# A change to a kernel

A Trainium2 kernel in Tile. Each change is traced through the code before it is run; then its result is given, and at the end why.

## The inputs

From the reference program:

~~~python
D_MODEL = 2048
BATCH = 1
SEQ = 256
DEPTH = 2
N_MIXERS = 2
N_SSD_LAYERS = (DEPTH + 1) // 2
N_DSA_LAYERS = DEPTH // 2
DN_ALPHA = (2.0 * DEPTH) ** 0.25
DN_BETA = (8.0 * DEPTH) ** -0.25
LN_EPS = 1e-5
RMS_EPS = 1e-6
SSD_EXPAND = 2
SSD_D_INNER = SSD_EXPAND * D_MODEL
SSD_HEAD_DIM = 64
SSD_N_HEADS = SSD_D_INNER // SSD_HEAD_DIM
SSD_N_GROUPS = 8
SSD_HEADS_PER_GROUP = SSD_N_HEADS // SSD_N_GROUPS
SSD_D_STATE = 128
SSD_D_CONV = 4
SSD_CHUNK = 256
SSD_CONV_DIM = SSD_D_INNER + 2 * SSD_N_GROUPS * SSD_D_STATE
SSD_IN_DIM = SSD_D_INNER + SSD_CONV_DIM + SSD_N_HEADS
SSD_NORM_GROUP = SSD_D_INNER // SSD_N_GROUPS
DSA_N_HEADS = 32
DSA_HEAD_DIM = 128
DSA_WIDTH = DSA_N_HEADS * DSA_HEAD_DIM
DSA_Q_RANK = 512
DSA_KV_RANK = 256
IDX_N_HEADS = 16
IDX_HEAD_DIM = 64
IDX_TOPK = 256
Q_BLOCK = 128
DSA_IN_DIM = DSA_Q_RANK + DSA_KV_RANK + IDX_HEAD_DIM + IDX_N_HEADS + DSA_WIDTH
kernel_name = 'hybrid_ssd_dsa_deepnorm'
~~~

The reference program's inputs, by name, type and shape:

~~~text
x: float32 [1, 256, 2048]
ssd_w_in: float32 [1, 2048, 10304]
ssd_conv_w: float32 [1, 4, 6144]
ssd_conv_b: float32 [1, 6144]
ssd_dt_bias: float32 [1, 64]
ssd_a_log: float32 [1, 64]
ssd_d_skip: float32 [1, 64]
ssd_norm_g: float32 [1, 4096]
ssd_w_out: float32 [1, 4096, 2048]
dsa_w_in: float32 [1, 2048, 4944]
dsa_q_norm_g: float32 [1, 512]
dsa_kv_norm_g: float32 [1, 256]
dsa_w_uq: float32 [1, 512, 4096]
dsa_w_uk: float32 [1, 32, 256, 128]
dsa_w_uv: float32 [1, 32, 256, 128]
dsa_w_idx_q: float32 [1, 512, 1024]
dsa_w_out: float32 [1, 4096, 2048]
ln_g: float32 [2, 2048]
ln_b: float32 [2, 2048]
~~~

## The kernel

This version passes the check below. Parts that the changes do not touch are left out, as marked.

~~~python
import math
from contextlib import ExitStack
import concourse.bass as bass
import concourse.tile as tile
from concourse import mybir
from concourse.masks import make_identity
from concourse._compat import with_exitstack
F32 = mybir.dt.float32
F32R = mybir.dt.float32r
I32 = mybir.dt.int32
AF = mybir.ActivationFunctionType
ALU = mybir.AluOpType
PSUM = bass.MemoryType.PSUM
P = 128
T = 256
D = 2048
KT = D // P
NG = 8
NH1 = 64
NH2 = 32
NIX = 16
ALPHA = 4.0 ** 0.25
LN_EPS = 1e-5
RMS_EPS = 1e-6
ATT_SCALE = 128.0 ** -0.5
BIG = 1.5e38
GONE = -3.4e38
MAGIC = 1597463007.0
# ... lines 29 to 32 left out
PC_CONV = 0
PC_NORM = 240
PC_SKIP = 272
PC_LNG = 304
PC_LNB = 320
PC_QG = 336
PC_KVG = 340
PC_N = 342
RAW = 3
SPLIT = 4
EARLY = 4
class Unit:
    def __init__(self, src, width, pe):
        self.src, self.width, self.pe = src, width, pe
class Stream:
    def __init__(self, nc, wraw, whi, wlo):
        self.nc, self.wraw, self.whi, self.wlo = nc, wraw, whi, wlo
        self.units, self.starts, self.active = [], {}, []
        self.raws, self.parts = {}, {}
        self.pos = self.ready = 0
        self.limit = 1 << 30
    def add(self, src, width, pe):
        self.units.append(Unit(src, width, pe))
        return len(self.units) - 1
    def side(self, i, gen):
        self.starts.setdefault(i, []).append(gen)
    def load(self, i):
        if i < len(self.units):
            u = self.units[i]
            r = self.wraw.tile([P, 1024], F32, tag="raw", name=f"raw{i}")
            self.nc.sync.dma_start(r[:, :u.width], u.src)
            self.raws[i] = r
    def convert(self, i, eng):
        if i < len(self.units):
            w = self.units[i].width
            r = self.raws.pop(i)
            h = self.whi.tile([P, 1024], F32R, tag="hi", name=f"hi{i}")
            l = self.wlo.tile([P, 1024], F32R, tag="lo", name=f"lo{i}")
            self.nc.scalar.activation(h[:, :w], r[:, :w], AF.Copy)
            eng.tensor_sub(l[:, :w], r[:, :w], h[:, :w].bitcast(F32))
            self.parts[i] = (h, l)
        self.load(i + RAW)
    def convert_to(self, end, eng=None):
        while self.ready < min(end, self.limit):
            self.convert(self.ready, eng or self.nc.vector)
            self.ready += 1
    def run(self, end):
        while self.pos < end:
            i = self.pos
            self.convert_to(i + SPLIT)
            self.units[i].pe(*self.parts.pop(i))
            self.active += [fn(*a) for fn, *a in self.starts.pop(i, [])]
            self.active = [g for g in self.active if next(g, self) is not self]
            self.pos += 1
    def drain(self):
        for g in self.active:
            for _ in g:
                pass
        self.active = []
@with_exitstack
def trunk_kernel(ctx: ExitStack, tc: tile.TileContext, x, xt, w1, wdt, dtp, prm, wo1,
# ... lines 94 to 96 left out
    cpool = ctx.enter_context(tc.tile_pool(name="cpool", bufs=1))
    big = ctx.enter_context(tc.tile_pool(name="big", bufs=1))
    wraw = ctx.enter_context(tc.tile_pool(name="wraw", bufs=RAW))
    whi = ctx.enter_context(tc.tile_pool(name="whi", bufs=SPLIT))
    wlo = ctx.enter_context(tc.tile_pool(name="wlo", bufs=SPLIT))
    dram = ctx.enter_context(tc.tile_pool(name="dram", bufs=1, space=bass.MemoryType.DRAM))
    p_acc = ctx.enter_context(tc.tile_pool(name="p_acc", bufs=3, space=PSUM))
    p_y = ctx.enter_context(tc.tile_pool(name="p_y", bufs=2, space=PSUM))
    p_m = ctx.enter_context(tc.tile_pool(name="p_m", bufs=2, space=PSUM))
    p_s = ctx.enter_context(tc.tile_pool(name="p_s", bufs=1, space=PSUM))
    st = Stream(nc, wraw, whi, wlo)
    v = nc.vector
    def acc_tile(name):
        return p_acc.tile([P, 512], F32, tag="acc", name=name)
    def y_tile(name):
        return p_y.tile([P, 512], F32, tag="y", name=name)
    def m_tile(name):
        return p_m.tile([P, 512], F32, tag="m", name=name)
    def s_tile(name):
        return p_s.tile([P, 512], F32, tag="s", name=name)
    xT = big.tile([P, KT, 2 * T], F32R, tag="A", name="xT")
    scr = big.tile([P, 8192], F32, tag="C", name="scr")
    xr = scr[:, 0:4096].rearrange("p (k t) -> p k t", k=KT)
    w_dt = scr[:, 4096:5120].rearrange("p (k c) -> p k c", k=KT)
    par = cpool.tile([P, PC_N], F32, tag="par", name="par")
    dtb = cpool.tile([NH1, 2], F32, tag="dtb", name="dtb")
    nc.sync.dma_start(xr[:, 0:2, :], xt[:, 0:2, :])
    nc.gpsimd.dma_start(w_dt, wdt)
    nc.sync.dma_start(xr[:, 2:6, :], xt[:, 2:6, :])
    nc.gpsimd.dma_start(xr[:, 6:11, :], xt[:, 6:11, :])
    nc.sync.dma_start(xr[:, 11:16, :], xt[:, 11:16, :])
    nc.gpsimd.dma_start(dtb, dtp)
    nc.gpsimd.dma_start(par, prm)
    ident = cpool.tile([P, P], F32, tag="ident", name="ident")
    make_identity(nc, ident)
    cmask = cpool.tile([P, 384], F32, tag="cmask", name="cmask")
    nc.gpsimd.memset(cmask, 1.0)
    for a, w in ((0, 256), (256, 128)):
        nc.gpsimd.affine_select(out=cmask[:, a:a + w], in_=cmask[:, a:a + w], pattern=[[1, w]],
                                compare_op=ALU.is_ge, fill=0.0, base=0, channel_multiplier=-1)
    sel = cpool.tile([P, 2, 64], F32, tag="sel", name="sel")
    nc.gpsimd.memset(sel, 0.0)
    rowsel = cpool.tile([P, 2, P], F32, tag="rowsel", name="rowsel")
    nc.gpsimd.memset(rowsel, 1.0)
    rstdz = [cpool.tile([P, T], F32, tag=f"rstdz{k}", name=f"rstdz{k}") for k in range(2)]
    for k in range(2):
        nc.gpsimd.memset(sel[:, k, k:k + 1], 1.0 / 512.0)
        nc.gpsimd.affine_select(out=rowsel[:, k, :], in_=rowsel[:, k, :], pattern=[[0, P]],
                                compare_op=ALU.is_equal, fill=0.0, base=-k, channel_multiplier=1)
        nc.gpsimd.memset(rstdz[k], 0.0)
    convh = cpool.tile([P, 240], F32, tag="convh", name="convh")
    yg = [big.tile([P, KT, 2 * T], F32R, tag="B", name="yg0"), None]
    def rsqrt(pool, dst, val, n, w, tag):
        t = pool.tile([n, w], F32, tag=tag, name=tag)
        v.tensor_scalar(t.bitcast(I32), val.bitcast(I32), 1, None, op0=ALU.logical_shift_right)
        v.tensor_scalar(dst.bitcast(I32), t.bitcast(I32), -1, MAGIC, op0=ALU.mult, op1=ALU.add)
        for k in range(3):
            v.tensor_mul(t, dst, dst)
            v.scalar_tensor_tensor(t, t, -0.5, val, op0=ALU.mult, op1=ALU.mult)
            v.scalar_tensor_tensor(dst, t, 1.5, dst, op0=ALU.add, op1=ALU.mult)
            yield
    def rsqrt1(dst, val, t):
        v.tensor_scalar(t.bitcast(I32), val.bitcast(I32), 1, None, op0=ALU.logical_shift_right)
        v.tensor_scalar(dst.bitcast(I32), t.bitcast(I32), -1, MAGIC1, op0=ALU.mult, op1=ALU.add)
        for a in (A0, A1, A2):
            v.tensor_scalar(t, dst, dst, val, op0=ALU.mult, op1=ALU.mult)
            v.scalar_tensor_tensor(dst, t, -3.0 * a * a, dst, op0=ALU.add, op1=ALU.mult)
    def now(gen):
        for _ in gen:
            pass
    ssd = ExitStack()
    sp1 = ssd.enter_context(tc.tile_pool(name="sp1", bufs=1))
    sp2 = ssd.enter_context(tc.tile_pool(name="sp2", bufs=2))
    sp3 = ssd.enter_context(tc.tile_pool(name="sp3", bufs=3))
    acs_d = dram.tile([NH1, T], F32, tag="acs_d", name="acs_d")
    dtk = sp1.tile([P, 2, NH1], F32, tag="dtk", name="dtk")
    ask = sp1.tile([P, 2, NH1], F32, tag="ask", name="ask")
    p_dt = y_tile("p_dt")
    def small(k, n=T):
        return scr[0:NH1, 5120 + T * k:5120 + T * k + n]
    def dt_steps():
        x0, e, s, z, q, dtT, acs = (small(k) for k in range(7))
        an = small(7, 1)
        nc.scalar.activation(x0, p_dt[0:NH1, 0:T], AF.Identity, bias=dtb[:, 0:1])
        nc.scalar.activation(an, dtb[:, 1:2], AF.Exp)
        v.scalar_tensor_tensor(e, x0, -1.0, x0, op0=ALU.mult, op1=ALU.min)
        v.tensor_scalar_mul(an, an, -1.0)
        nc.scalar.activation(e, e, AF.Exp)
        v.tensor_scalar_add(s, e, 2.0)
        v.reciprocal(z, s)
# ... lines 187 to 195 left out
        yield
        v.scalar_tensor_tensor(q, q, 1.0, s, op0=ALU.add, op1=ALU.mult)
        v.tensor_scalar_max(x0, x0, 0.0)
        v.scalar_tensor_tensor(dtT, q, 2.0, x0, op0=ALU.mult, op1=ALU.add)
        v.tensor_scalar_mul(x0, dtT, an)
        v.tensor_tensor_scan(acs, x0, x0, 0.0, ALU.add, ALU.bypass)
        nc.gpsimd.dma_start(acs_d, acs)
        yield
        yield
        pt = m_tile("p_dtt")
        for k, src in enumerate((dtT, acs)):
            for h in range(2):
                o = k * 128 + h * 64
                nc.tensor.transpose(pt[:, o:o + 64], src[:, h * P:(h + 1) * P],
                                    ident[0:NH1, 0:NH1])
        yield
        v.tensor_copy(dtk.rearrange("p a b -> p (a b)"), pt[:, 0:128])
        v.tensor_copy(ask.rearrange("p a b -> p (a b)"), pt[:, 128:256])
        yield
        yg[1] = big.tile([P, KT, 2 * T], F32R, tag="C", name="yg1")
        yield
    def stream_w(half, cell, name):
        def pe(h, l):
            if half == 0:
                cell["ps"] = acc_tile(name)
            ps, src = cell["ps"][:, 0:T], cell["x"][0]
            for k in range(8):
                kt = half * 8 + k
                hk, lk = h[:, k * P:(k + 1) * P], l[:, k * P:(k + 1) * P]
                xh, xl = src[:, kt, 0:T], src[:, kt, T:2 * T]
                nc.tensor.matmul(ps, hk, xh, start=(kt == 0), stop=False)
                nc.tensor.matmul(ps, hk, xl, start=False, stop=False)
                nc.tensor.matmul(ps, lk, xh, start=False, stop=(kt == 15))
        return pe
    G = [dict() for _ in range(NG)]
    MS = {}
    def conv_steps(g, kind, ci, cc, cell):
        ps = cell["ps"]
        acc = sp3.tile([P, T], F32, tag="cacc", name=f"ca{cc}")
        rw = sp3.tile([P, T], F32, tag="craw", name=f"cr{cc}")
        def w(k):
            return convh[:, cc * 5 + k:cc * 5 + k + 1]
        nc.scalar.activation(acc, ps[:, 0:T], AF.Identity, scale=w(3), bias=w(4))
        nc.scalar.activation(rw, ps[:, 0:T], AF.Copy)
        yield
        for k in (2, 1, 0):
            d = 3 - k
            v.scalar_tensor_tensor(acc[:, d:], rw[:, :T - d], w(k), acc[:, d:],
                                   op0=ALU.mult, op1=ALU.add)
        yield
        nc.scalar.activation(rw, acc, AF.Tanh)
        yield
        if kind == "x":
            dst = sp2.tile([P, T], F32, tag="xs", name=f"xs{g}_{ci}", bufs=13)
        else:
            dst = sp1.tile([P, T], F32, tag=kind, name=f"{kind}{g}")
        v.scalar_tensor_tensor(dst, rw, 1.0, acc, op0=ALU.add, op1=ALU.mult)
        G[g][(kind, ci)] = dst
        yield
    def z_steps(g, ci, cell):
        ps = cell["ps"]
        th = sp3.tile([P, T], F32, tag="craw", name=f"zt{g}_{ci}")
        nc.scalar.activation(th, ps[:, 0:T], AF.Tanh, scale=0.5)
        yield
        zs = sp2.tile([P, T], F32, tag="zs", name=f"zs{g}_{ci}", bufs=4)
        v.scalar_tensor_tensor(zs, th, 1.0, ps[:, 0:T], op0=ALU.add, op1=ALU.mult)
        G[g][("z", ci)] = zs
        yield
    def cb_steps(g):
        pm = m_tile(f"cb{g}")
        b, c = G[g][("B", 0)], G[g][("C", 0)]
        nc.tensor.matmul(pm[:, 0:256], b[:, 0:P], c, start=True, stop=True)
        nc.tensor.matmul(pm[:, 256:384], b[:, P:T], c[:, P:T], start=True, stop=True)
        yield
        cm = sp2.tile([P, 384], F32, tag="cbm", name=f"cbm{g}")
        v.tensor_mul(cm, pm[:, 0:384], cmask)
        G[g]["cbm"] = cm
        yield
    def abc_steps(g, c):
        h = g * 8 + 2 * c
        a = sp3.tile([P, 2, T], F32, tag="abc", name=f"abc{h}")
        nc.gpsimd.dma_start(a, acs_d[h:h + 2, :].rearrange("(o h) t -> o h t", o=1)
                            .broadcast_to([P, 2, T]))
        G[g][("abc", c)] = a
        yield
    def m_steps(g, c):
        a = G[g].pop(("abc", c))
        es = []
        for k in range(2):
            hh = g * 8 + 2 * c + k
            e = sp3.tile([P, 384], F32, tag="E", name=f"E{hh}")
            v.tensor_scalar(e[:, 0:256], a[:, k, :], ask[:, 0, hh:hh + 1], 0.0,
                            op0=ALU.subtract, op1=ALU.min)
            v.tensor_scalar(e[:, 256:384], a[:, k, P:T], ask[:, 1, hh:hh + 1], 0.0,
                            op0=ALU.subtract, op1=ALU.min)
            es.append(e)
        yield
        for e in es:
            nc.scalar.activation(e, e, AF.Exp)
        yield
        ms = []
        for k, e in enumerate(es):
            hh = g * 8 + 2 * c + k
            m = sp2.tile([P, 384], F32, tag="M", name=f"M{hh}", bufs=4)
            cm = G[g]["cbm"]
            for s, a, b in ((0, 0, 256), (1, 256, 384)):
                v.scalar_tensor_tensor(m[:, a:b], e[:, a:b], dtk[:, s, hh:hh + 1], cm[:, a:b],
                                       op0=ALU.mult, op1=ALU.mult)
            ms.append(m)
        G[g][("M", c)] = ms
        yield
    def xst_steps(g, half):
        xsT = sp3.tile([P, 2, 2, P], F32, tag="xsT", name=f"xsT{g}_{half}")
        pm = m_tile(f"pxs{g}_{half}")
        for c in (0, 1):
            for s in (0, 1):
                o = (2 * c + s) * P
                nc.tensor.transpose(pm[:, o:o + P],
                                    G[g][("x", 2 * half + c)][:, s * P:(s + 1) * P], ident)
        yield
        nc.scalar.activation(xsT.rearrange("p c s k -> p (c s k)"), pm, AF.Copy)
        G[g][("xsT", half)] = xsT
        yield
    def y_steps(g, c):
        ms = G[g].pop(("M", c))
        py = y_tile(f"y{g}_{c}")
        xsT = G[g][("xsT", c // 2)]
        for s in (0, 1):
            ws = slice(s * 256, 256 + s * 128)
            for k in (0, 1):
                ks = slice(64 * k, 64 * k + 64)
                nc.tensor.matmul(py[ks, s * P:T], xsT[:, c % 2, s, ks], ms[k][:, ws],
                                 start=(s == 0), stop=(s == 1), skip_group_check=True)
        yield
        vt = G[g][("x", c)]
        j = PC_SKIP + g * 4 + c
        v.scalar_tensor_tensor(vt, vt, par[:, j:j + 1], py[:, 0:T], op0=ALU.mult, op1=ALU.add)
        v.tensor_mul(vt, vt, G[g].pop(("z", c)))
        yield
        sq = sp1.tile([P, T], F32, tag="sq", name=f"sq{g}_{c}")
        nc.scalar.activation(sq, vt, AF.Square)
        yield
        yield
        b, k = divmod(g, 2)
        if k == 0 and c == 0:
            MS[b] = s_tile(f"ms{b}")
        nc.tensor.matmul(MS[b][0:64, 0:T], sel[:, k, :], sq,
                         start=(k == 0 and c == 0), stop=(k == 1 and c == 3))
        yield
    def norm_steps(b):
        rs = rstdz[b % 2]
        ms = sp1.tile([2, T], F32, tag="msv", name=f"msv{b}")
        v.tensor_scalar_add(ms, MS[b][0:2, 0:T], 4.0 * RMS_EPS)
        yield from rsqrt(sp1, rs[0:2, :], ms, 2, T, "rq")
        yield
        yield
        pr = m_tile(f"rb{b}")
        for k in (0, 1):
            nc.tensor.matmul(pr[:, k * T:(k + 1) * T], rowsel[:, k, :], rs, start=True, stop=True)
        yield
        rb = sp1.tile([P, 512], F32, tag="rb", name=f"rbs{b}")
        nc.scalar.activation(rb, pr, AF.Copy)
        yield
        fts = {}
        for c in range(10):
            if c > 1:
                cc = 8 * b + c - 2
                dst = yg[cc // 16][:, cc % 16, :]
                v.tensor_sub(dst[:, T:2 * T], fts.pop(c - 2), dst[:, 0:T].bitcast(F32))
            if 0 < c < 9:
                cc = 8 * b + c - 1
                nc.scalar.activation(yg[cc // 16][:, cc % 16, 0:T], fts[c - 1], AF.Copy)
            if c < 8:
                g, cc = 2 * b + c // 4, 8 * b + c
                ft = fts[c] = sp3.tile([P, T], F32, tag="yf", name=f"yf{cc}")
                v.scalar_tensor_tensor(ft, G[g].pop(("x", c % 4)),
                                       par[:, PC_NORM + cc:PC_NORM + cc + 1],
                                       rb[:, (c // 4) * T:(c // 4 + 1) * T],
                                       op0=ALU.mult, op1=ALU.mult)
            yield
    xcell = [xT]
    for g in range(NG):
        for kind, n in (("B", 1), ("C", 1), ("x", 4), ("z", 4)):
            for ci in range(n):
                cell = {"x": xcell}
                for half in range(2):
                    k = len(st.units)
                    i = st.add(w1[k], 1024, stream_w(half, cell, f"acc{k}"))
                if kind == "z":
                    st.side(i, (z_steps, g, ci, cell))
                else:
                    cc = {"x": g * 4 + ci, "B": 32 + g, "C": 40 + g}[kind]
                    st.side(i, (conv_steps, g, kind, ci, cc, cell))
    n_ssd = len(st.units)
    def out_proj(arr, act, name, evac, lead, tail):
        cells = [{} for _ in range(4)]
        def mm(n, kb, h, l, half):
            ps = cells[n]["ps"][half]
            for k in range(2):
                kk = kb * 2 + k
                a = act[kk // 16][:, kk % 16, :]
                ah = a[:, half * P:(half + 1) * P]
                al = a[:, T + half * P:T + (half + 1) * P]
                hs, ls = h[:, k * 512:(k + 1) * 512], l[:, k * 512:(k + 1) * 512]
                nc.tensor.matmul(ps, ah, hs, start=(kk == 0), stop=False)
                nc.tensor.matmul(ps, ah, ls, start=False, stop=False)
                nc.tensor.matmul(ps, al, hs, start=False, stop=(kk == 31))
        held = []
        def unit(n, kb):
            def pe(h, l):
                if kb == 0:
                    mk = (acc_tile, y_tile)[n % 2]
                    cells[n]["ps"] = [mk(f"{name}{n}_{j}") for j in range(2)]
                mm(n, kb, h, l, 0)
                if n == 3 and kb >= 12:
                    held.append((n, kb, h, l))
                    if kb == 15:
                        tail(cells[n], held, mm)
                else:
                    mm(n, kb, h, l, 1)
            i = st.add(arr[n * 16 + kb], 1024, pe)
            if kb == 15 and n < 3:
                for half in range(2):
                    st.side(i, (evac, n, half, cells[n]))
        for n in (0, 1):
            for kb in range(lead):
                unit(n, kb)
        for n in (0, 1):
            for kb in range(lead, 16):
                unit(n, kb)
        for n in (2, 3):
            for kb in range(16):
                unit(n, kb)
    L = {}
    def residual(n, half, cell):
        cs = slice(n * 512, (n + 1) * 512)
        rr = L["r"][:, half, cs]
        v.scalar_tensor_tensor(rr, L["x"][:, half, cs], ALPHA, cell["ps"][half],
                               op0=ALU.mult, op1=ALU.add)
        v.bn_stats(L["st"][:, half, n, :], rr)
        yield
    out_proj(wo1, yg, "o1_", residual, 12, lambda *a: L["tail1"](*a))
    n_o1 = len(st.units)
    st.limit = n_o1
    st.side(0, (dt_steps,))
    for g in range(NG):
        u = 20 * g
        gap = 5 if g < 7 else 2
        st.side(u + 9, (cb_steps, g))
        st.side(u + 13, (xst_steps, g, 0))
        st.side(u + 18, (xst_steps, g, 1))
        for c in range(4):
            st.side(max(u + 5 + gap * c, 9 + c), (abc_steps, g, c))
            st.side(u + 13 + gap * c, (m_steps, g, c))
            st.side(u + 18 + max(gap * c, 2 * c), (y_steps, g, c))
        if g % 2:
            st.side(u + 18 + gap * 3 + 6, (norm_steps, g // 2))
    for i in range(RAW):
        st.load(i)
    for a, b in ((0, 2), (2, 6), (6, 11), (11, 16)):
        nc.scalar.activation(xT[:, a:b, 0:T], xr[:, a:b, :], AF.Copy)
        v.tensor_sub(xT[:, a:b, T:2 * T], xr[:, a:b, :], xT[:, a:b, 0:T].bitcast(F32))
    for kt in range(KT):
        nc.tensor.matmul(p_dt[0:NH1, 0:T], w_dt[:, kt, :], xr[:, kt, :],
                         start=(kt == 0), stop=(kt == KT - 1))
    v.tensor_scalar_mul(convh, par[:, PC_CONV:PC_CONV + 240], 0.5)
    st.run(n_ssd + 27)
    ssd.close()
    d1 = ctx.enter_context(tc.tile_pool(name="d1", bufs=1))
    d2 = ctx.enter_context(tc.tile_pool(name="d2", bufs=2))
    rx = big.tile([P, 4, D], F32, tag="A", name="rx")
    L["r"], L["x"] = rx[:, 0:2, :], rx[:, 2:4, :]
    L["st"] = d1.tile([P, 2, 4, 6], F32, tag="st", name="st1")
    for n in range(2):
        cs = slice(n * 1024, (n + 1) * 1024)
        nc.gpsimd.dma_start(L["x"][:, :, cs], x[:, cs].rearrange("(h p) c -> p h c", p=P))
    x1_d = dram.tile([P, 2, D], F32, tag="x1_d", name="x1_d")
    def ln_stats(half):
        mv, rs, ve, t = (d1.tile([P, k], F32, tag=f"{t}{half}", name=f"{t}{half}")
                         for t, k in (("mv", 2), ("rs", 1), ("ve", 1), ("t", 1)))
        v.bn_aggr(mv, L["st"][:, half].rearrange("p a b -> p (a b)"))
        v.tensor_scalar_add(ve, mv[:, 1:2], LN_EPS)
        rsqrt1(rs, ve, t)
        return mv, rs
    X1 = []
    def stream_tok(kb, width, cell, name, held=None):
        def mm(kb, h, l, half):
            ps = cell["ps"][half][:, 0:width]
            for k in range(2):
                kt = kb * 2 + k
                ah = X1[0][:, kt, half * P:(half + 1) * P]
                al = X1[0][:, kt, T + half * P:T + (half + 1) * P]
                hs, ls = h[:, k * width:(k + 1) * width], l[:, k * width:(k + 1) * width]
                nc.tensor.matmul(ps, ah, hs, start=(kt == 0), stop=False)
                nc.tensor.matmul(ps, ah, ls, start=False, stop=False)
                nc.tensor.matmul(ps, al, hs, start=False, stop=(kt == 15))
        def pe(h, l):
            if kb == 0:
                cell["ps"] = [acc_tile(f"{name}{j}") for j in range(2)]
            mm(kb, h, l, 0)
            if held is None:
                mm(kb, h, l, 1)
                return
            held.append((kb, h, l))
            if len(held) == EARLY:
                L["second_half"](0)
                for a in held:
                    mm(*a, 1)
                L["second_half"](1)
        return pe
    GT = {}
    def gate_steps(h, cell):
        ps = cell["ps"]
        th = d2.tile([P, T], F32, tag="og", name=f"gth{h}", bufs=3)
        nc.scalar.activation(th, ps[:, 0:T], AF.Tanh, scale=0.5)
        yield
        g = d2.tile([P, T], F32, tag="gate", name=f"gate{h}", bufs=12)
        v.scalar_tensor_tensor(g, th, 1.0, ps[:, 0:T], op0=ALU.add, op1=ALU.mult)
        GT[h] = g
        yield
    def add_gate(h):
        cell = {"x": xcell}
        for half in range(2):
            i = st.add(wg[h * 2 + half], 1024, stream_w(half, cell, f"g{h}"))
        st.side(i, (gate_steps, h, cell))
    A = {}
    def lat_norm(cell, width, g0, nt, name, dst):
        bs = d1.tile([P, 2, 6], F32, tag=name + "b", name=name + "b")
        mv = d1.tile([P, 2, 2], F32, tag=name + "m", name=name + "m")
        ss = d1.tile([P, 2], F32, tag=name + "s", name=name + "s")
        rs = d1.tile([P, 2], F32, tag=name + "r", name=name + "r")
        ps, tok, dst = cell["ps"], A[name], A[dst]
        for half in range(2):
            nc.scalar.activation(tok[:, half, :], ps[half][:, 0:tok.shape[2]], AF.Copy)
            v.bn_stats(bs[:, half], ps[half][:, 0:width])
        yield
        for half in range(2):
            v.bn_aggr(mv[:, half, :], bs[:, half])
        v.tensor_mul(ss, mv[:, :, 0], mv[:, :, 0])
        v.scalar_tensor_tensor(ss, ss, RMS_EPS, mv[:, :, 1], op0=ALU.add, op1=ALU.add)
        now(rsqrt(d1, rs, ss, P, 2, "sq"))
        for half in range(2):
            v.tensor_scalar_mul(tok[:, half, 0:width], tok[:, half, 0:width], rs[:, half:half + 1])
        yield
        yield
        for q in range(nt // 2):
            pm = m_tile(f"{name}t{q}")
            for k in range(2):
                for half in range(2):
                    o = k * T + half * P
                    c = (2 * q + k) * P
                    nc.tensor.transpose(pm[:, o:o + P], tok[:, half, c:c + P], ident)
            yield
            for k in range(2):
                kt = 2 * q + k
                gs = par[:, g0 + kt:g0 + kt + 1]
                hi, lo = dst[:, kt, 0:T], dst[:, kt, T:2 * T]
                nc.scalar.activation(hi, pm[:, k * T:(k + 1) * T], AF.Copy, scale=gs)
                v.scalar_tensor_tensor(lo, pm[:, k * T:(k + 1) * T], gs, hi.bitcast(F32),
                                       op0=ALU.mult, op1=ALU.subtract)
# ... lines 556 to 564 left out
        pm = m_tile("kdt")
        for half in range(2):
# ... lines 567 to 583 left out
    for _ in range(3):
        add_gate(next(gates))
    def idx_pe(q, cell):
        def pe(h, l):
            cell["ps"] = acc_tile(f"ix{q}")
            for k in range(2):
                ps = cell["ps"][:, k * T:(k + 1) * T]
                for kt in range(4):
                    o = (k * 4 + kt) * P
                    nc.tensor.matmul(ps, h[:, o:o + P], cqT[:, kt, 0:T], start=(kt == 0), stop=False)
                    nc.tensor.matmul(ps, h[:, o:o + P], cqT[:, kt, T:2 * T], start=False, stop=False)
                    nc.tensor.matmul(ps, l[:, o:o + P], cqT[:, kt, 0:T], start=False, stop=(kt == 3))
        return pe
    def idx_steps(q, cell):
# ... lines 598 to 604 left out
        for k in range(2):
# ... lines 606 to 613 left out
            nc.scalar.activation(ra, pa, AF.Relu)
            nc.scalar.activation(rb, pb[:, 0:T], AF.Relu)
            for j in range(2):
                hd = 2 * c + j
                v.scalar_tensor_tensor(sc[:, 128:384], ra[:, j * T:(j + 1) * T],
                                       wi[:, 1, hd:hd + 1], sc[:, 128:384],
                                       op0=ALU.mult, op1=ALU.add)
                v.scalar_tensor_tensor(sc[:, 0:128], rb[:, j * P:(j + 1) * P],
                                       wi[:, 0, hd:hd + 1], sc[:, 0:128],
                                       op0=ALU.mult, op1=ALU.add)
        yield
    def top_steps():
        sc = A["sc"]
        for k in range(8):
            for j, (a, b) in enumerate(((0, 128), (128, 384))):
                m8 = d2.tile([P, 8], F32, tag=f"m8{j}", name=f"m8_{k}_{j}")
                v.max(m8, sc[:, a:b])
                v.match_replace(sc[:, a:b], m8, sc[:, a:b], GONE)
            if k % 2:
                yield
        v.tensor_scalar(mb, sc, -3.2e38, -BIG, op0=ALU.is_gt, op1=ALU.mult)
        v.tensor_add(mb, mb, A["cb"])
        yield
    for q in range(4):
        cell = {}
        i = st.add(wix[q], 1024, idx_pe(q, cell))
        st.side(i, (idx_steps, q, cell))
    st.side(i + 5, (top_steps,))
    for _ in range(3):
        add_gate(next(gates))
    PR = {}
    def pair_a(p):
        def pe(h, l):
            pk, pv = acc_tile(f"k{p}"), acc_tile(f"v{p}")
            for k in range(2):
                ps = pk[:, k * T:(k + 1) * T]
                for ct in range(2):
                    o = ct * 256 + k * P
                    nc.tensor.matmul(ps, h[:, o:o + P], ckvT[:, ct, 0:T], start=(ct == 0), stop=False)
                    nc.tensor.matmul(ps, h[:, o:o + P], ckvT[:, ct, T:2 * T], start=False, stop=False)
                    nc.tensor.matmul(ps, l[:, o:o + P], ckvT[:, ct, 0:T], start=False, stop=(ct == 1))
            for s in range(2):
                ps = pv[:, s * T:(s + 1) * T]
                for ct in range(2):
                    o = 512 + ct * 256
                    ch = ckvT[:, ct, s * P:(s + 1) * P]
                    cl = ckvT[:, ct, T + s * P:T + (s + 1) * P]
                    nc.tensor.matmul(ps, ch, h[:, o:o + T], start=(ct == 0), stop=False)
                    nc.tensor.matmul(ps, ch, l[:, o:o + T], start=False, stop=False)
                    nc.tensor.matmul(ps, cl, h[:, o:o + T], start=False, stop=(ct == 1))
            PR[p] = {"pk": pk, "pv": pv}
        return pe
    def pair_b(p):
        def pe(h, l):
            pq = acc_tile(f"q{p}")
            for k in range(2):
                ps = pq[:, k * T:(k + 1) * T]
                for kt in range(4):
                    o = (k * 4 + kt) * P
                    nc.tensor.matmul(ps, h[:, o:o + P], cqT[:, kt, 0:T], start=(kt == 0), stop=False)
                    nc.tensor.matmul(ps, h[:, o:o + P], cqT[:, kt, T:2 * T], start=False, stop=False)
                    nc.tensor.matmul(ps, l[:, o:o + P], cqT[:, kt, 0:T], start=False, stop=(kt == 3))
            PR[p]["pq"] = pq
        return pe
    def evac_steps(p, names):
        for nm in names:
            t = d2.tile([P, 2, T], F32, tag="h" + nm, name=f"h{nm}{p}", bufs=3)
            nc.scalar.activation(t.rearrange("p a b -> p (a b)"), PR[p]["p" + nm], AF.Copy)
            PR[p][nm] = t
        yield
    def head_steps(h):
# ... lines 685 to 690 left out
        lg = d2.tile([P, 384], F32, tag="lg", name=f"lgs{h}")
        mx = d2.tile([P, 2], F32, tag="mx", name=f"mx{h}")
        sm = d2.tile([P, 2], F32, tag="sm", name=f"sm{h}")
        rn = d2.tile([P, 2], F32, tag="rn", name=f"rn{h}")
# ... lines 695 to 710 left out
        pt = m_tile(f"pt{h}")
# ... lines 712 to 714 left out
        prT = d2.tile([P, 384], F32, tag="prT", name=f"prT{h}")
# ... lines 716 to 719 left out
        nc.tensor.matmul(po[:, 0:T], vv[:, 0, k * P:(k + 1) * P], prT[:, 0:256],
                         start=True, stop=False)
        nc.tensor.matmul(po[:, P:T], vv[:, 1, k * P:(k + 1) * P], prT[:, 256:384],
                         start=False, stop=True)
        yield
        og = d2.tile([P, T], F32, tag="og", name=f"og{h}", bufs=3)
        v.tensor_mul(og, po[:, 0:T], GT.pop(h))
        if h == 0:
            OG.append(big.tile([P, KT, 2 * T], F32R, tag="A", name="og0"))
        if h == 16:
            OG.append(big.tile([P, KT, 2 * T], F32R, tag="C", name="og1"))
        dst = OG[h // 16][:, h % 16, :]
        yield
        nc.scalar.activation(dst[:, 0:T], og, AF.Copy)
        yield
        v.tensor_sub(dst[:, T:2 * T], og, dst[:, 0:T].bitcast(F32))
        yield
    OG = []
    left = NH2 - 6
    for p in range(NH2 // 2):
        src = wab[2 * p]
        i = st.add(wab[2 * p], 1024, pair_a(p))
        st.side(i, (evac_steps, p, ("k", "v")))
        i = st.add(wab[2 * p + 1], 1024, pair_b(p))
        st.side(i, (evac_steps, p, ("q",)))
        st.side(i + 2, (head_steps, 2 * p))
        st.side(i + 5, (head_steps, 2 * p + 1))
        n = (left * (p + 1)) // 16 - (left * p) // 16
        for _ in range(n):
            add_gate(next(gates))
    n_heads = len(st.units)
    def residual2(n, half, cell):
        cs = slice(n * 512, (n + 1) * 512)
        rr = L["r"][:, half, cs]
        v.scalar_tensor_tensor(rr, rr, ALPHA, cell["ps"][half], op0=ALU.mult, op1=ALU.add)
        v.bn_stats(L["st"][:, half, n, :], rr)
        yield
    out_proj(wo2, OG, "o2_", residual2, 13, lambda *a: L["tail2"](*a))
    pts = {}
    def normed(half):
        mv, rs = ln_stats(half)
        for n in range(4):
            s = L["r"][:, half, n * 512:(n + 1) * 512]
            v.tensor_scalar(s, s, mv[:, 0:1], rs, op0=ALU.subtract, op1=ALU.mult)
    def turn(half, q):
        pts[half, q] = pm = (m_tile, m_tile, s_tile, y_tile)[q](f"x1t{half}{q}")
        for j in range(4):
            kt = 4 * q + j
            nc.tensor.transpose(pm[:, j * P:(j + 1) * P], L["r"][:, half, kt * P:(kt + 1) * P],
                                ident)
    def put(half, q):
        t = d2.tile([P, 4, P], F32, tag="hv", name=f"x1f{half}{q}", bufs=3)
        for j in range(4):
            kt = 4 * q + j
            gs, bs = (par[:, c + kt:c + kt + 1] for c in (PC_LNG, PC_LNB))
            nc.scalar.activation(t[:, j, :], pts[half, q][:, j * P:(j + 1) * P], AF.Identity,
                                 scale=gs, bias=bs)
        hi, lo = (X1[0][:, 4 * q:4 * q + 4, o + half * P:o + (half + 1) * P] for o in (0, T))
        v.tensor_copy(hi, t)
        v.tensor_sub(lo, t, hi.bitcast(F32))
    def tail1(cell, held, mm):
        now(residual(3, 0, cell))
        normed(0)
        X1.append(big.tile([P, KT, 2 * T], F32R, tag="B", name="x1T"))
# ... lines 784 to 791 left out
        st.limit = n_o1 + EARLY
# ... lines 793 to 802 left out
    def second_half(k):
        if k == 0:
            for q in range(4):
                turn(1, q)
        for q in range(2 * k, 2 * k + 2):
            put(1, q)
        st.limit = 1 << 30
    L.update(tail1=tail1, second_half=second_half)
    st.run(n_o1)
    st.drain()
    sC = big.tile([P, 8192], F32, tag="C", name="sC")
    o = [0]
    def area(*shape):
        n = math.prod(shape)
        t = sC[:, o[0]:o[0] + n]
        o[0] += n
        if len(shape) == 2:
            t = t.rearrange("p (a b) -> p a b", a=shape[0])
        elif len(shape) == 3:
            t = t.rearrange("p (a b c) -> p a b c", a=shape[0], b=shape[1])
        return t
# ... lines 824 to 826 left out
    ckvT = d1.tile([P, 2, 2 * T], F32R, tag="ckvT", name="ckvT")
    cqT = d1.tile([P, 4, 2 * T], F32R, tag="cqT", name="cqT")
    A.update(ckvT=ckvT, cqT=cqT)
    mb = d1.tile([P, 384], F32, tag="mb", name="mb")
# ... lines 831 to 833 left out
        nc.gpsimd.affine_select(out=A["cb"][:, a:a + w], in_=A["cb"][:, a:a + w],
                                pattern=[[-1, w]], compare_op=ALU.is_ge, fill=-BIG, base=b,
                                channel_multiplier=1)
    nc.gpsimd.tensor_copy(A["sc"], A["cb"])
    st.run(n_o1 + EARLY)
    for n in range(4):
        cs = slice(n * 512, (n + 1) * 512)
        gb = [d2.tile([P, 512], F32, tag=t, name=f"gb{n}_{t}", bufs=3) for t in ("hk", "hq")]
        for k in range(2):
            nc.gpsimd.dma_start(gb[k], lnr[k:k + 1, cs].broadcast_to([P, 512]))
        for half in range(2):
# ... lines 845 to 848 left out
    def last(cell, held, mm):
        def stats(half):
            now(residual2(3, half, cell))
            mv, rs = ln_stats(half)
            nm = d1.tile([P, 1], F32, tag=f"nm{half}", name=f"nm{half}")
            v.scalar_tensor_tensor(nm, mv[:, 0:1], -1.0, rs, op0=ALU.mult, op1=ALU.mult)
            return mv, rs, nm
        def finish(half, n, on_v, mv, rs, nm):
            cs = slice(n * 512, (n + 1) * 512)
            s = L["r"][:, half, cs]
            if on_v:
                v.scalar_tensor_tensor(s, s, mv[:, 0:1], gbf[:, 0, cs],
                                       op0=ALU.subtract, op1=ALU.mult)
                v.scalar_tensor_tensor(s, s, rs, gbf[:, 1, cs], op0=ALU.mult, op1=ALU.add)
            else:
                nc.scalar.activation(s, s, AF.Identity, scale=rs, bias=nm)
                nc.gpsimd.tensor_mul(s, s, gbf[:, 0, cs])
                nc.gpsimd.tensor_add(s, s, gbf[:, 1, cs])
            nc.sync.dma_start(out[half * P:(half + 1) * P, cs], s)
        s0 = stats(0)
        finish(0, 0, False, *s0)
        finish(0, 1, False, *s0)
        finish(0, 2, True, *s0)
        for a in held:
            mm(*a, 1)
        s1 = stats(1)
        finish(0, 3, True, *s0)
        finish(1, 0, False, *s1)
        for n in (1, 2, 3):
            finish(1, n, True, *s1)
    L["tail2"] = last
    st.run(n_heads)
    fin = big.tile([P, 4, D], F32, tag="B", name="fin")
    L["r"], gbf = fin[:, 0:2, :], fin[:, 2:4, :]
    nc.gpsimd.dma_start(fin[:, 0:2, :], x1_d)
    nc.gpsimd.dma_start(gbf, lnr[2:4, :].rearrange("(o h) t -> o h t", o=1).broadcast_to([P, 2, D]))
    st.run(len(st.units))
    st.drain()
def _arrays(i):
    import numpy as np
    def blocks(w, cols):
        k, n = w.shape
        w = w.reshape(k // 256, 2, P, n // cols, cols).transpose(3, 0, 2, 1, 4)
        return w.reshape(-1, P, 2 * cols)
    def columns(w):
        n = w.shape[1]
        return w.reshape(2, 8, P, n // P, P).transpose(3, 0, 2, 1, 4).reshape(-1, P, 1024)
    def chan(a):
        a = a.reshape((-1, P) + a.shape[1:])
        return np.swapaxes(a, 0, 1).reshape(P, -1)
# ... lines 899 to 911 left out
    def pairs(w, nk):
        return w.reshape(nk, P, 16, 256).transpose(2, 1, 0, 3)
# ... lines 914 to 933 left out
def kernel(**inputs):
# ... lines 935 to 941 left out
    for name, a in _arrays({k: _np.asarray(a) for k, a in inputs.items()}).items():
        a = _np.ascontiguousarray(a)
        arrays[f"in_{name}_dram"] = a
        args.append(nc.dram_tensor(f"in_{name}_dram", a.shape, _mybir.dt.from_np(a.dtype), kind="ExternalInput").ap())
    args.append(nc.dram_tensor("out_0_dram", (T, D), _mybir.dt.float32, kind="ExternalOutput").ap())
# ... lines 947 to 951 left out
~~~

## The check

Each version is built for the chip and then run in the instruction-level simulator with its race detector on. The run must end, and the outputs must be finite and agree with the reference within bounds. A version can fail by a data race, a semaphore race, a deadlock, NaN or inf, wrong values, a read of memory that it has not written, or a refusal by the build. The simulator fills memory that was never written with NaN and refuses most reads of bytes that still belong to an earlier tile. Tile gives a tile its slot at its first write; tiles of one tag take their slots in the order in which the code first writes them, while other ready work may be reordered; a deadlock over slots is found when the kernel is built.

## Change 1, to the kernel above

~~~diff
--- before.py
+++ after.py
@@ -40,6 +40,8 @@
 PC_N = 342
 RAW = 3
 SPLIT = 4
+DT_AT = 2
+ON_ACT = 1
 EARLY = 4
 class Unit:
     def __init__(self, src, width, pe):
@@ -120,11 +122,6 @@
     w_dt = scr[:, 4096:5120].rearrange("p (k c) -> p k c", k=KT)
     par = cpool.tile([P, PC_N], F32, tag="par", name="par")
     dtb = cpool.tile([NH1, 2], F32, tag="dtb", name="dtb")
-    nc.sync.dma_start(xr[:, 0:2, :], xt[:, 0:2, :])
-    nc.gpsimd.dma_start(w_dt, wdt)
-    nc.sync.dma_start(xr[:, 2:6, :], xt[:, 2:6, :])
-    nc.gpsimd.dma_start(xr[:, 6:11, :], xt[:, 6:11, :])
-    nc.sync.dma_start(xr[:, 11:16, :], xt[:, 11:16, :])
     nc.gpsimd.dma_start(dtb, dtp)
     nc.gpsimd.dma_start(par, prm)
     ident = cpool.tile([P, P], F32, tag="ident", name="ident")
@@ -136,14 +133,8 @@
                                 compare_op=ALU.is_ge, fill=0.0, base=0, channel_multiplier=-1)
     sel = cpool.tile([P, 2, 64], F32, tag="sel", name="sel")
     nc.gpsimd.memset(sel, 0.0)
-    rowsel = cpool.tile([P, 2, P], F32, tag="rowsel", name="rowsel")
-    nc.gpsimd.memset(rowsel, 1.0)
-    rstdz = [cpool.tile([P, T], F32, tag=f"rstdz{k}", name=f"rstdz{k}") for k in range(2)]
     for k in range(2):
         nc.gpsimd.memset(sel[:, k, k:k + 1], 1.0 / 512.0)
-        nc.gpsimd.affine_select(out=rowsel[:, k, :], in_=rowsel[:, k, :], pattern=[[0, P]],
-                                compare_op=ALU.is_equal, fill=0.0, base=-k, channel_multiplier=1)
-        nc.gpsimd.memset(rstdz[k], 0.0)
     convh = cpool.tile([P, 240], F32, tag="convh", name="convh")
     yg = [big.tile([P, KT, 2 * T], F32R, tag="B", name="yg0"), None]
     def rsqrt(pool, dst, val, n, w, tag):
@@ -154,7 +145,6 @@
             v.tensor_mul(t, dst, dst)
             v.scalar_tensor_tensor(t, t, -0.5, val, op0=ALU.mult, op1=ALU.mult)
             v.scalar_tensor_tensor(dst, t, 1.5, dst, op0=ALU.add, op1=ALU.mult)
-            yield
     def rsqrt1(dst, val, t):
         v.tensor_scalar(t.bitcast(I32), val.bitcast(I32), 1, None, op0=ALU.logical_shift_right)
         v.tensor_scalar(dst.bitcast(I32), t.bitcast(I32), -1, MAGIC1, op0=ALU.mult, op1=ALU.add)
@@ -214,19 +204,23 @@
         yield
         yg[1] = big.tile([P, KT, 2 * T], F32R, tag="C", name="yg1")
         yield
+    def mm3(ps, hk, lk, both, first, last):
+        nc.tensor.matmul(ps, hk, both, start=first, stop=False, skip_group_check=True)
+        nc.tensor.matmul(ps[:, 0:T], lk, both[:, 0:T], start=False, stop=last,
+                         skip_group_check=True)
     def stream_w(half, cell, name):
         def pe(h, l):
             if half == 0:
                 cell["ps"] = acc_tile(name)
-            ps, src = cell["ps"][:, 0:T], cell["x"][0]
             for k in range(8):
-                kt = half * 8 + k
-                hk, lk = h[:, k * P:(k + 1) * P], l[:, k * P:(k + 1) * P]
-                xh, xl = src[:, kt, 0:T], src[:, kt, T:2 * T]
-                nc.tensor.matmul(ps, hk, xh, start=(kt == 0), stop=False)
-                nc.tensor.matmul(ps, hk, xl, start=False, stop=False)
-                nc.tensor.matmul(ps, lk, xh, start=False, stop=(kt == 15))
+                kt, ks = half * 8 + k, slice(k * P, (k + 1) * P)
+                mm3(cell["ps"], h[:, ks], l[:, ks], cell["x"][0][:, kt, :], kt == 0, kt == 15)
         return pe
+    def halves(dst, ps):
+        nc.scalar.activation(dst, ps[:, T:2 * T], AF.Copy)
+        yield
+        v.tensor_add(dst, ps[:, 0:T], dst)
+        yield
     G = [dict() for _ in range(NG)]
     MS = {}
     def conv_steps(g, kind, ci, cc, cell):
@@ -235,8 +229,8 @@
         rw = sp3.tile([P, T], F32, tag="craw", name=f"cr{cc}")
         def w(k):
             return convh[:, cc * 5 + k:cc * 5 + k + 1]
-        nc.scalar.activation(acc, ps[:, 0:T], AF.Identity, scale=w(3), bias=w(4))
-        nc.scalar.activation(rw, ps[:, 0:T], AF.Copy)
+        yield from halves(rw, ps)
+        nc.scalar.activation(acc, rw, AF.Identity, scale=w(3), bias=w(4))
         yield
         for k in (2, 1, 0):
             d = 3 - k
@@ -254,11 +248,12 @@
         yield
     def z_steps(g, ci, cell):
         ps = cell["ps"]
+        zs = sp2.tile([P, T], F32, tag="zs", name=f"zs{g}_{ci}", bufs=4)
+        yield from halves(zs, ps)
         th = sp3.tile([P, T], F32, tag="craw", name=f"zt{g}_{ci}")
-        nc.scalar.activation(th, ps[:, 0:T], AF.Tanh, scale=0.5)
-        yield
-        zs = sp2.tile([P, T], F32, tag="zs", name=f"zs{g}_{ci}", bufs=4)
-        v.scalar_tensor_tensor(zs, th, 1.0, ps[:, 0:T], op0=ALU.add, op1=ALU.mult)
+        nc.scalar.activation(th, zs, AF.Tanh, scale=0.5)
+        yield
+        v.scalar_tensor_tensor(zs, th, 1.0, zs, op0=ALU.add, op1=ALU.mult)
         G[g][("z", ci)] = zs
         yield
     def cb_steps(g):
@@ -284,23 +279,23 @@
         for k in range(2):
             hh = g * 8 + 2 * c + k
             e = sp3.tile([P, 384], F32, tag="E", name=f"E{hh}")
-            v.tensor_scalar(e[:, 0:256], a[:, k, :], ask[:, 0, hh:hh + 1], 0.0,
-                            op0=ALU.subtract, op1=ALU.min)
-            v.tensor_scalar(e[:, 256:384], a[:, k, P:T], ask[:, 1, hh:hh + 1], 0.0,
-                            op0=ALU.subtract, op1=ALU.min)
+            for s, o in ((0, 0), (1, 256)):
+                src, dst = a[:, k, s * P:T], e[:, o:o + T - s * P]
+                if k < ON_ACT:
+                    nc.scalar.activation(dst, src, AF.Relu, scale=-1.0, bias=ask[:, s, hh:hh + 1])
+                else:
+                    v.tensor_scalar(dst, src, ask[:, s, hh:hh + 1], 0.0,
+                                    op0=ALU.subtract, op1=ALU.min)
             es.append(e)
         yield
-        for e in es:
-            nc.scalar.activation(e, e, AF.Exp)
+        for k, e in enumerate(es):
+            nc.scalar.activation(e, e, AF.Exp, scale=-1.0 if k < ON_ACT else 1.0)
         yield
         ms = []
         for k, e in enumerate(es):
             hh = g * 8 + 2 * c + k
             m = sp2.tile([P, 384], F32, tag="M", name=f"M{hh}", bufs=4)
-            cm = G[g]["cbm"]
-            for s, a, b in ((0, 0, 256), (1, 256, 384)):
-                v.scalar_tensor_tensor(m[:, a:b], e[:, a:b], dtk[:, s, hh:hh + 1], cm[:, a:b],
-                                       op0=ALU.mult, op1=ALU.mult)
+            v.tensor_mul(m, e, G[g]["cbm"])
             ms.append(m)
         G[g][("M", c)] = ms
         yield
@@ -309,11 +304,14 @@
         pm = m_tile(f"pxs{g}_{half}")
         for c in (0, 1):
             for s in (0, 1):
-                o = (2 * c + s) * P
+                o = (2 * s + c) * P
                 nc.tensor.transpose(pm[:, o:o + P],
                                     G[g][("x", 2 * half + c)][:, s * P:(s + 1) * P], ident)
         yield
-        nc.scalar.activation(xsT.rearrange("p c s k -> p (c s k)"), pm, AF.Copy)
+        h0 = g * 8 + 4 * half
+        v.tensor_mul(xsT.rearrange("p s c (k q) -> p s (c k) q", k=2),
+                     pm.rearrange("p (s h q) -> p s h q", s=2, h=4),
+                     dtk[:, :, h0:h0 + 4].unsqueeze(3).broadcast_to([P, 2, 4, 64]))
         G[g][("xsT", half)] = xsT
         yield
     def y_steps(g, c):
@@ -324,7 +322,7 @@
             ws = slice(s * 256, 256 + s * 128)
             for k in (0, 1):
                 ks = slice(64 * k, 64 * k + 64)
-                nc.tensor.matmul(py[ks, s * P:T], xsT[:, c % 2, s, ks], ms[k][:, ws],
+                nc.tensor.matmul(py[ks, s * P:T], xsT[:, s, c % 2, ks], ms[k][:, ws],
                                  start=(s == 0), stop=(s == 1), skip_group_check=True)
         yield
         vt = G[g][("x", c)]
@@ -343,18 +341,23 @@
                          start=(k == 0 and c == 0), stop=(k == 1 and c == 3))
         yield
     def norm_steps(b):
-        rs = rstdz[b % 2]
-        ms = sp1.tile([2, T], F32, tag="msv", name=f"msv{b}")
-        v.tensor_scalar_add(ms, MS[b][0:2, 0:T], 4.0 * RMS_EPS)
-        yield from rsqrt(sp1, rs[0:2, :], ms, 2, T, "rq")
-        yield
-        yield
-        pr = m_tile(f"rb{b}")
-        for k in (0, 1):
-            nc.tensor.matmul(pr[:, k * T:(k + 1) * T], rowsel[:, k, :], rs, start=True, stop=True)
-        yield
-        rb = sp1.tile([P, 512], F32, tag="rb", name=f"rbs{b}")
-        nc.scalar.activation(rb, pr, AF.Copy)
+        ms = sp1.tile([2, T], F32, tag="ms", name=f"msv{b}")
+        nc.scalar.activation(ms, MS[b][0:2, 0:T], AF.Copy)
+        md, rd = (dram.tile([2, T], F32, tag=t, name=f"{t}{b}") for t in ("ms_d", "rs_d"))
+        nc.gpsimd.dma_start(md, ms)
+        col = sp1.tile([P, 4], F32, tag="col", name=f"col{b}")
+        rcl = sp1.tile([P, 4], F32, tag="rcl", name=f"rcl{b}")
+        nc.gpsimd.dma_start(col, md.rearrange("g (q j) -> (g q) j", j=4))
+        yield
+        yield
+        yield
+        v.tensor_scalar_add(col, col, 4.0 * RMS_EPS)
+        rsqrt(sp1, rcl, col, P, 4, "rq")
+        nc.gpsimd.dma_start(rd.rearrange("g (q j) -> (g q) j", j=4), rcl)
+        rb = sp1.tile([P, 2, T], F32, tag="rb", name=f"rbs{b}")
+        nc.gpsimd.dma_start(rb, rd.rearrange("(o g) t -> o g t", o=1).broadcast_to([P, 2, T]))
+        yield
+        yield
         yield
         fts = {}
         for c in range(10):
@@ -370,9 +373,10 @@
                 ft = fts[c] = sp3.tile([P, T], F32, tag="yf", name=f"yf{cc}")
                 v.scalar_tensor_tensor(ft, G[g].pop(("x", c % 4)),
                                        par[:, PC_NORM + cc:PC_NORM + cc + 1],
-                                       rb[:, (c // 4) * T:(c // 4 + 1) * T],
-                                       op0=ALU.mult, op1=ALU.mult)
+                                       rb[:, c // 4, :], op0=ALU.mult, op1=ALU.mult)
             yield
+            if b < 3:
+                yield
     xcell = [xT]
     for g in range(NG):
         for kind, n in (("B", 1), ("C", 1), ("x", 4), ("z", 4)):
@@ -437,7 +441,7 @@
     out_proj(wo1, yg, "o1_", residual, 12, lambda *a: L["tail1"](*a))
     n_o1 = len(st.units)
     st.limit = n_o1
-    st.side(0, (dt_steps,))
+    st.side(DT_AT, (dt_steps,))
     for g in range(NG):
         u = 20 * g
         gap = 5 if g < 7 else 2
@@ -450,11 +454,26 @@
             st.side(u + 18 + max(gap * c, 2 * c), (y_steps, g, c))
         if g % 2:
             st.side(u + 18 + gap * 3 + 6, (norm_steps, g // 2))
-    for i in range(RAW):
-        st.load(i)
-    for a, b in ((0, 2), (2, 6), (6, 11), (11, 16)):
+    def load_x(a, b):
+        nc.sync.dma_start(xr[:, a:b, :], xt[:, a:b, :])
+    def split_x(a, b):
         nc.scalar.activation(xT[:, a:b, 0:T], xr[:, a:b, :], AF.Copy)
         v.tensor_sub(xT[:, a:b, T:2 * T], xr[:, a:b, :], xT[:, a:b, 0:T].bitcast(F32))
+    load_x(0, 4)
+    st.load(0)
+    load_x(4, 8)
+    load_x(8, 12)
+    st.load(1)
+    load_x(12, 16)
+    st.load(2)
+    nc.sync.dma_start(w_dt, wdt)
+    split_x(0, 4)
+    st.convert_to(1)
+    split_x(4, 8)
+    split_x(8, 12)
+    st.convert_to(2)
+    split_x(12, 16)
+    st.run(DT_AT)
     for kt in range(KT):
         nc.tensor.matmul(p_dt[0:NH1, 0:T], w_dt[:, kt, :], xr[:, kt, :],
                          start=(kt == 0), stop=(kt == KT - 1))
@@ -506,11 +525,12 @@
     GT = {}
     def gate_steps(h, cell):
         ps = cell["ps"]
+        g = d2.tile([P, T], F32, tag="gate", name=f"gate{h}", bufs=12)
+        yield from halves(g, ps)
         th = d2.tile([P, T], F32, tag="og", name=f"gth{h}", bufs=3)
-        nc.scalar.activation(th, ps[:, 0:T], AF.Tanh, scale=0.5)
-        yield
-        g = d2.tile([P, T], F32, tag="gate", name=f"gate{h}", bufs=12)
-        v.scalar_tensor_tensor(g, th, 1.0, ps[:, 0:T], op0=ALU.add, op1=ALU.mult)
+        nc.scalar.activation(th, g, AF.Tanh, scale=0.5)
+        yield
+        v.scalar_tensor_tensor(g, th, 1.0, g, op0=ALU.add, op1=ALU.mult)
         GT[h] = g
         yield
     def add_gate(h):
@@ -533,7 +553,7 @@
             v.bn_aggr(mv[:, half, :], bs[:, half])
         v.tensor_mul(ss, mv[:, :, 0], mv[:, :, 0])
         v.scalar_tensor_tensor(ss, ss, RMS_EPS, mv[:, :, 1], op0=ALU.add, op1=ALU.add)
-        now(rsqrt(d1, rs, ss, P, 2, "sq"))
+        rsqrt(d1, rs, ss, P, 2, "sq")
         for half in range(2):
             v.tensor_scalar_mul(tok[:, half, 0:width], tok[:, half, 0:width], rs[:, half:half + 1])
         yield
@@ -629,8 +649,7 @@
                 m8 = d2.tile([P, 8], F32, tag=f"m8{j}", name=f"m8_{k}_{j}")
                 v.max(m8, sc[:, a:b])
                 v.match_replace(sc[:, a:b], m8, sc[:, a:b], GONE)
-            if k % 2:
-                yield
+            yield
         v.tensor_scalar(mb, sc, -3.2e38, -BIG, op0=ALU.is_gt, op1=ALU.mult)
         v.tensor_add(mb, mb, A["cb"])
         yield
@@ -639,7 +658,7 @@
         i = st.add(wix[q], 1024, idx_pe(q, cell))
         st.side(i, (idx_steps, q, cell))
     st.side(i + 5, (top_steps,))
-    for _ in range(3):
+    for _ in range(5):
         add_gate(next(gates))
     PR = {}
     def pair_a(p):
@@ -735,7 +754,7 @@
         v.tensor_sub(dst[:, T:2 * T], og, dst[:, 0:T].bitcast(F32))
         yield
     OG = []
-    left = NH2 - 6
+    left = NH2 - 8
     for p in range(NH2 // 2):
         src = wab[2 * p]
         i = st.add(wab[2 * p], 1024, pair_a(p))
@@ -864,18 +883,22 @@
                 nc.scalar.activation(s, s, AF.Identity, scale=rs, bias=nm)
                 nc.gpsimd.tensor_mul(s, s, gbf[:, 0, cs])
                 nc.gpsimd.tensor_add(s, s, gbf[:, 1, cs])
-            nc.sync.dma_start(out[half * P:(half + 1) * P, cs], s)
+        def store(half, n):
+            cs = slice(n * 512, (n + 1) * 512)
+            nc.sync.dma_start(out[half * P:(half + 1) * P, cs], L["r"][:, half, cs])
         s0 = stats(0)
+        finish(0, 2, True, *s0)
         finish(0, 0, False, *s0)
         finish(0, 1, False, *s0)
-        finish(0, 2, True, *s0)
         for a in held:
             mm(*a, 1)
         s1 = stats(1)
+        finish(1, 0, False, *s1)
         finish(0, 3, True, *s0)
-        finish(1, 0, False, *s1)
         for n in (1, 2, 3):
             finish(1, n, True, *s1)
+        for a in ((0, 2), (0, 0), (0, 1), (0, 3), (1, 1), (1, 0), (1, 2), (1, 3)):
+            store(*a)
     L["tail2"] = last
     st.run(n_heads)
     fin = big.tile([P, 4, D], F32, tag="B", name="fin")
~~~

### Trace

1. The diff in order.
 - Constants `DT_AT`, `ON_ACT`. Input DMAs move out of the head of the kernel; `rowsel` and `rstdz` go.
 - `rsqrt` loses its `yield`.
 - `mm3` and `halves`: all 512 columns of an acc bank; tags craw, zs.
 - `conv_steps`, `z_steps`: sum two bank halves.
 - `m_steps`: one head on ScalarE; `dtk` leaves M.
 - `xst_steps`, `y_steps`: xsT becomes [s, c, k], scaled by `dtk`.
 - `norm_steps`: DRAM tags ms_d, rs_d; tags ms, col, rcl, rb; twice the yields for b<3.
 - Startup order, `st.run(DT_AT)`, `dt_steps` at unit 2.
 - `gate_steps`: tags gate, og. `lat_norm` calls `rsqrt` plainly. `top_steps` yields each trip; gates 3+5+24.
 - `last`: stores gathered at the end.

2. Startup: is each byte written before use? `load_x` covers xr 0:4, 4:8, 8:12, 12:16, and `split_x` writes the same ranges of xT. All four splits stand before `st.run(2)`, so `pe` of unit 0 reads a full xT. `w_dt` is loaded before the `p_dt` matmuls. Loads 0, 1, 2 fill the three raw slots; `convert_to(1)` reads raw0, then issues load 3, which needs raw0's slot: the reader is traced first. Run index 0 converts up to unit 3 (four hi slots); index 1 converts unit 4 after `pe` 0 consumed hi0. No cycle over slots arises.

3. convh is written after `st.run(2)`. Does unit 1's `conv_steps` read it too early? At index 1 only `nc.scalar.activation(dst, ps[:, T:2 * T], AF.Copy)` runs; index 2 adds; `w(3)` is first read at index 3. The write lies between 1 and 2. Ordered.

4. `dt_steps` starts at 2, after the `p_dt` matmuls, so its first read has data. It must write acs_d by index 9 (`max(..., 9 + c)`) and ask by 13. With n yields in left-out lines 187-195, the DMA lands at 3+n, the copies at 6+n: n up to 6 suffices. Those lines are not shown; nothing printed breaks it.

5. `mm3`: `start=first` clears the bank's bits once, on the 512-wide matmul. Then `lk` adds into columns 0:256 with bits set; later 512-wide matmuls add to both halves. The Trainium skill's PSUM page says that a matmul without first_mm adds where the bit is set, and that last_mm has no effect, so the missing stop on the upper half is harmless; `skip_group_check=True` covers the group check. Output is 512 fp32, one bank. The sum h·xh + h·xl + l·xh is the old one. In `halves`, each instruction has one PSUM input.

6. Tags with shifted lives. Conv from unit i: rw written at i, last read at i+5, dst at i+5. Group 0 craw: x at 5, 7, 9, 11 live to 10, 12, 14, 16; z's th at 15, 17, 19, 21, each two indices; the next B at 21, C 23, x 25. Tile at 15 needs the one of 7 (ended 12); 19 needs 11's (ended 16); 25 needs 21's th (ended 22); 29 needs 23's (ended 28). Holds. zs at 13, 15, 17, 19 is read by y at 19, 24, 29, 34, and the next group writes at 33, 35, 37, 39. In the last group y reads at offsets 19, 21, 23, 25 and z results exist at 16, 18, 20, 22.

7. Are G entries set in time? B at 6, C at 8, `cb_steps` at 9. x at 10, 12, 14, 16; xst at 13 and 18. Each precedes.

8. `m_steps`: Relu(-a + ask) then Exp with scale -1 equals exp(min(a - ask, 0)). Slices: s=0 gives 256 at 0, s=1 gives 128 at 256. M drops dt on source token s; xsT rows are token s, and `dtk[:, :, h0:h0+4]` with h = 2c+k gives head g*8+4*half+2c+k, y's head. pm offset (2s+c)*128 matches "(s h q)" with 2·4·64=512, and y reads `xsT[:, s, c % 2, ks]`. The broadcast operand has three free dims with a zero step, SBUF, beside one PSUM input: legal.

9. `norm_steps`: is MS read before its slot is retaken? b's last matmul is at 40b+57, the read at 40b+59, MS[b+1]'s first write at 40b+62. Good. md [2,256] viewed as (g q) j gives [128,4]; rcl returns through the same view; rb [P,2,T] reads it row by row. Writer and reader go through dram-pool tiles, which Tile tracks with semaphores. The DMA page's warning that one queue does not order dependent DMAs is met by those waits. `rsqrt`, now a plain function, completes before the rd store.

10. Does the slower loop starve xs (13 slots)? b=0 starts at 59, loop at 65+2c; tile 0 read at 65, tile 13 written at 72; tile 2 at 69 against 76; tile 7 at 79 against 110. Holds. b=2 starts 139, cc=23 finished at 163; the unit reading it is 171. b=3 starts at 140+18+12=170, loop at 176; cc 24+c' finished at 178+c'. Unit 184 reads cc 24-25 (179), unit 186 cc 28-29 (183), unit 187 cc 30-31 (185). The generator ends at 186, inside `st.run(187)`, before `ssd.close()`.

11. acc slots. At 160, o1 takes two slots while z of 159 still holds one until index 160; the others ended by 158. In attention, a gate ending at j+3 is still read at j+4, where pair_a takes two tiles: pq's and the earlier one are dead, so no wait runs backwards.

12. gate tag: the first write moved one step earlier. Eight gates precede the pairs; gate 12 is the first of p=3, written at pair-relative 17, while head 0 starts at 3 and must pop within 14 steps. Gate 13: 19 against 6. Later slack is wider. `head_steps` is partly left out, so its yield count is not printed. Gate 31 is set at b+7, head 31 starts at b+5. The og tag holds two-step th and three-step og; the older head is traced first.

13. `top_steps`: starts i+5, mb at i+13; with five gates pair_b is i+12 and head 0 i+14. Gates total 3+5+24=32. Any other caller wrapping `rsqrt` in `now` would be in left-out lines; none is printed.

14. Stores: eight pairs (half, n), all distinct, each after its `finish`. The outputs are complete.

15. Nothing printed fails. The riskiest new access is the DRAM round trip of the norm, closed by tracked tiles and `nc.gpsimd.dma_start(rb, rd...)` following the rd write; left-out yield counts in `dt_steps` and `head_steps` keep a residue of doubt. The forecast is a pass.

Verdict before the run: it passes the check (chance of passing: 82 in 100).

### Result

The version passed the check.

## Why change 1 passed

A near version produced NaN or inf:

~~~text
NonfiniteError: dt.float32@abc6_827_set:[[512, 128], [1, 256]]_acted has 1 nonfinite elements, 0.0030517578125%
~~~

From that version to this one (the hunks that bear on the fault; 12 others are left out):

~~~diff
--- before.py
+++ after.py
@@ -41,4 +41,6 @@
 RAW = 3
 SPLIT = 4
+DT_AT = 2
+ON_ACT = 1
 EARLY = 4
 class Unit:
@@ -172,5 +161,5 @@
     acs_d = dram.tile([NH1, T], F32, tag="acs_d", name="acs_d")
     dtk = sp1.tile([P, 2, NH1], F32, tag="dtk", name="dtk")
-    nas = sp1.tile([P, 2, NH1], F32, tag="nas", name="nas")
+    ask = sp1.tile([P, 2, NH1], F32, tag="ask", name="ask")
     p_dt = y_tile("p_dt")
     def small(k, n=T):
@@ -212,5 +201,5 @@
         yield
         v.tensor_copy(dtk.rearrange("p a b -> p (a b)"), pt[:, 0:128])
-        v.tensor_scalar_mul(nas.rearrange("p a b -> p (a b)"), pt[:, 128:256], -1.0)
+        v.tensor_copy(ask.rearrange("p a b -> p (a b)"), pt[:, 128:256])
         yield
         yg[1] = big.tile([P, KT, 2 * T], F32R, tag="C", name="yg1")
@@ -291,7 +280,15 @@
             hh = g * 8 + 2 * c + k
             e = sp3.tile([P, 384], F32, tag="E", name=f"E{hh}")
-            nc.scalar.activation(e[:, 0:256], a[:, k, :], AF.Exp, bias=nas[:, 0, hh:hh + 1])
-            nc.scalar.activation(e[:, 256:384], a[:, k, P:T], AF.Exp, bias=nas[:, 1, hh:hh + 1])
+            for s, o in ((0, 0), (1, 256)):
+                src, dst = a[:, k, s * P:T], e[:, o:o + T - s * P]
+                if k < ON_ACT:
+                    nc.scalar.activation(dst, src, AF.Relu, scale=-1.0, bias=ask[:, s, hh:hh + 1])
+                else:
+                    v.tensor_scalar(dst, src, ask[:, s, hh:hh + 1], 0.0,
+                                    op0=ALU.subtract, op1=ALU.min)
             es.append(e)
+        yield
+        for k, e in enumerate(es):
+            nc.scalar.activation(e, e, AF.Exp, scale=-1.0 if k < ON_ACT else 1.0)
         yield
         ms = []
@@ -299,5 +296,5 @@
             hh = g * 8 + 2 * c + k
             m = sp2.tile([P, 384], F32, tag="M", name=f"M{hh}", bufs=4)
-            v.scalar_tensor_tensor(m, e, 1.0, G[g]["cbm"], op0=ALU.min, op1=ALU.mult)
+            v.tensor_mul(m, e, G[g]["cbm"])
             ms.append(m)
         G[g][("M", c)] = ms
~~~

The place most easily broken is the decay factor in `m_steps`, now split between two engines. `cmask` keeps columns not below the partition index; for the others `a - ask` is positive when the running sum falls. An exponential taken there can overflow fp32 before the mask acts. In the passing version no positive argument reaches it: for head 0 `AF.Relu, scale=-1.0, bias=ask[...]` gives a non-negative value and `Exp` takes it with scale -1; for head 1 `op0=ALU.subtract, op1=ALU.min` against 0.0 does the same. Both results are at most 1.

The near version ran `nc.scalar.activation(e[:, 0:256], a[:, k, :], AF.Exp, bias=nas[...])` on the raw difference and clamped afterwards with `op0=ALU.min`. The message names abc6, step 512 on 128 partitions, 256 columns: that operand, for group 0, c 3. Its 0.0030517578125% is one of 32768 elements, likely the largest difference, partition 127 at column 0; k is not named.

The deciding rule, that a nonfinite activation result stops the run even if a later `min` would bound it, comes from the message. Whether that `min` and the zero mask would rescue the near version on a chip was not run. The starting kernel was protected by `ALU.min` before `AF.Exp` on both heads.

The trace in hindsight. The forecast was right. Step 8 decided it: it derived exp(min(a - ask, 0)) for the ScalarE head and so showed the clamp kept, but it did not say that the clamp's place before `Exp` prevents overflow, and step 15 ranked the norm's DRAM round trip as riskiest instead.

Step 12 does not define its b. With b as the unit of `pair_b(15)` both numbers hold: gate 31's second unit is b+4, plus three yields gives b+7, and head 31 starts at b+5. Counted from `pair_a(15)` each would be one more, and the gap of two indices is the same. The order still rests on `head_steps`, partly left out.

The pass settles, in the simulator, the doubts on hidden yields in `dt_steps` and `head_steps`, and step 13's guess about a hidden `now` around `rsqrt`.

To carry over. When an exponential over masked entries is moved to another engine or merged with its subtraction, check that the argument is still bounded before `Exp`: here a clamp or mask after it came too late for the checker.
